# Transformer layer with two attention branches and a 32-expert feed-forward block

A Trainium2 kernel in raw Bass, and a series of changes to it. Each change is traced through the code, then its result is given.

The kernel streams weights through a six-slot SBUF ring, computes two attention branches with a gated merge, and then routes 256 tokens to 4 of 32 experts. The expert loop runs on the sync, tensor, scalar and vector engines at once; a per-expert class `k` selects the passes in `PASSES[k]`, where a pass with `G` groups puts `P // G` token slots on each of `G` row groups. The sum over experts stays in PSUM banks 0 to 3, viewed as `acc4`: bank `c` holds the 256 columns of quarter `c`, token block 0 in its first half and block 1 in its second. Bias matmuls initialise these banks, each expert adds its gated `Y`, and after the loop the scalar engine takes a root mean square and the vector engine scales the sum and adds the residual. Counting semaphores such as `gt_read`, `dn_read`, `s_ready` and `acc_done` order the engines.

## The inputs

The reference program's inputs, by name, type and shape:

~~~text
x: float32 [1, 256, 1024]
c: float32 [1, 1024]
positions: int32 [1, 256]
ada_w: float32 [1, 1024, 6144]
ada_b: float32 [1, 6144]
norm_mix_pre: float32 [1, 1024]
norm_mix_post: float32 [1, 1024]
norm_ffn_pre: float32 [1, 1024]
norm_ffn_post: float32 [1, 1024]
w_in: float32 [1, 1024, 5888]
w_branch_a: float32 [1, 256, 1024]
w_branch_b: float32 [1, 512, 1024]
w_out: float32 [1, 1024, 1024]
w_router: float32 [1, 1024, 32]
b_router: float32 [1, 32]
w_up: float32 [1, 32, 1024, 2048]
b_up: float32 [1, 32, 2048]
w_down: float32 [1, 32, 1024, 1024]
b_down: float32 [1, 32, 1024]
~~~

## The kernel

This version passes the check below. Parts that the changes do not touch are left out, as marked.

~~~python
from contextlib import ExitStack
import numpy as np
import concourse.bass as bass
from concourse import mybir
ALU = mybir.AluOpType
ACT = mybir.ActivationFunctionType
F32 = mybir.dt.float32
I32 = mybir.dt.int32
AX_X = mybir.AxisListType.X
ds = bass.ds
P = 128
D = 1024
KT = D // P
T = 256
TT = T // P
HD = 64
NG, SLOTS = 3, 4
DIL_W = NG * SLOTS * HD
SB_H = 8
SB_W = SB_H * HD
QA, KA, VA = 0, DIL_W, 2 * DIL_W
QB = 3 * DIL_W
KB, VB = QB + SB_W, QB + 2 * SB_W
GA = QB + 3 * SB_W
GB = GA + D
HALF = 8
E = 32
TOPK = 4
F = 1024
FT = F // P
LIMIT, ALPHA = 7.0, 1.702
EPS = 1e-6
SCALE = HD ** -0.5
NEG = -1e30
CW = 512
DQ = D // 4
RING = 6
PASSES = [[(4, 0)], [(2, 0)], [(2, 0), (4, 64)], [(1, 0)],
          [(1, 0), (4, 128)], [(1, 0), (2, 128)], [(1, 0), (1, 128)]]
CLASS_FROM = [33, 65, 97, 129, 161, 193]
NC = len(PASSES)
HALVES = [1, 1, 1, 1, 2, 2, 2]
TURN_BANKS = [[6], [4], [4, 5], [4, 6], [4, 5, 6], [4, 5, 6], [4, 5, 6, 7]]
GATHER_BANKS = [(5, 7), (6, 7), (7, 6), (5, 7), (4, 5), (4, 5), (4, 5)]
EXTRA_BANKS = (4, 5, 6, 4)
DOWN_BANKS = [[[4]], [[5]], [[4], [5]], [[4, 6]], [[4, 5], [6]], [[4, 5], [6]], [[4, 5], [6, 7]]]
MAX_U, MAX_T, MAX_D = 8, 4, 4
TRI = 384
def up_units(k):
    out = []
    for h in range(HALVES[k]):
        bank = 4
        for p, (G, _) in enumerate(PASSES[k]):
            each = 2 * F // HALVES[k] // G
            w = min(CW, each)
            for j in range(each // w):
                cols_ = [h * F + g * each + j * CW for g in range(G)]
                out.append((h, p, bank, w, cols_, h * each // 2 + j * CW // 2))
                bank += 1
    return out
def down_tiles(k, p):
    G = PASSES[k][p][0]
# ... lines 63 to 70 left out
C_ID = 0
C_EPS = C_ID + P
C_SEL = C_EPS + 1
C_FREQ = C_SEL + 1
C_FIRST = C_FREQ + HALF
C_ONE, C_LE, C_GE, C_ST, C_NG, C_IOTA = (C_FIRST + i * P for i in range(6))
C_MASK = C_IOTA + T
C_I32 = C_MASK + NG * P + NG * T
C_I64 = C_I32 + P
C_STACK = C_I64 + P
C_W = C_STACK + E
R_ADAB, R_G = 0, 48
R_C = R_G + 4 * KT
R_N = R_C + KT
# ... lines 85 to 109 left out
def two_pi_parts():
    a = np.float32(6.28125)
    b = np.float32(np.round((2 * np.pi - float(a)) * 2.0 ** 20) / 2.0 ** 20)
    return float(a), float(b), float(np.float32(2 * np.pi - float(a) - float(b)))
class Units:
    def __init__(self, full, free):
        self.full, self.free, self.count, self.place = full, free, [0] * 8, {}
    def add(self, name, bank):
        self.place[name] = (bank, self.count[bank])
        self.count[bank] += 1
    def bank(self, name):
        return self.place[name][0]
    def wait_free(self, eng, name):
        b, n = self.place[name]
        if not isinstance(n, int) or n > 0:
            eng.wait_ge(self.free[b], n)
    def wait_full(self, eng, name):
        b, n = self.place[name]
        eng.wait_ge(self.full[b], n + 1)
    def wait_read(self, eng, name):
        b, n = self.place[name]
        eng.wait_ge(self.free[b], n + 1)
def layer_kernel(nc, a, out):
    ctx = ExitStack()
    with ctx:
        def sb(name, width, dt=F32, rows=P):
            return ctx.enter_context(nc.sbuf_tensor(name, [rows, width], dt))
        def sem(name):
            return ctx.enter_context(nc.semaphore(name))
# ... lines 139 to 165 left out
        def slot(g):
            s = g % RING
            return ring[:, s * KT * CW:(s + 1) * KT * CW]
        def chunk(g, width=CW, kt=KT):
            return slot(g)[:, 0:kt * width].rearrange("p (k n) -> p k n", k=kt)
        x3 = x_res[:, :].rearrange("p (t d) -> p t d", t=TT)
        xn3 = xn[:, :].rearrange("p (t d) -> p t d", t=TT)
        hT3 = hT[:, :].rearrange("p (k t) -> p k t", k=KT)
        def region(at, shape):
            n = int(np.prod(shape))
            v = arena[:, at:at + n]
            if len(shape) == 2:
                v = v.rearrange("p (x y) -> p x y", x=shape[0])
            elif len(shape) == 3:
                v = v.rearrange("p (x y z) -> p x y z", x=shape[0], y=shape[1])
            return v
# ... lines 182 to 187 left out
        prob = xn[:, 0:NG * P + NG * T]
        probT = region(8704, (NG, TRI))
        merged = region(0, (KT, T))
        brw = region(2048, (4, T))
        h2 = region(8192, (TT, D))
        XT = region(2048, (KT, T))
        hid = region(4096, (2, F))
        hidT = region(6144, (2, F))
        Y = hid
        S = region(10240, (TT, T))
        Sg = region(10752, (2, TT * P))
        GT = region(11264, (2, T))
        xw = region(11776, (8, T))
        pick = yaT[:, :].rearrange("p (c m) -> p c m", c=4)
        lg = region(13824, (8, TT * E))
        posm = region(14336, (TT, E + 1))
        gate = region(14336 + 2 * (E + 1), (TT, E + 1))
        top = region(14336 + 4 * (E + 1), (TT, 8))
        posm2 = region(14336 + 4 * (E + 1) + 16, (TT, E + 1))
        posm64 = region(0, (TT, E + 1))
        gT = region(14592, (T,))
        lpT = region(10240, (T,))
        row2 = region(4096, (D,))
        def junk(tt):
            return arena[:, 8192 + tt * D:8192 + (tt + 1) * D]
        diag1 = hT[:, 0:D]
        diag2 = region(2048, (D,))
        psum = ctx.enter_context(nc.psum_tensor("psum", [P, 8 * 512], F32))
        ps = [psum[:, b * 512:(b + 1) * 512] for b in range(8)]
        acc4 = psum[:, 0:4 * 512].rearrange("p (c t n) -> p c t n", c=4, t=TT)
        bank_full = [sem(f"bank_full{b}") for b in range(8)]
        bank_free = [sem(f"bank_free{b}") for b in range(8)]
        slot_full = [sem(f"slot_full{s}") for s in range(RING)]
        ld_cst, ld_rows, ld_x, ld_pos, ld_small = map(sem, (
            "ld_cst", "ld_rows", "ld_x", "ld_pos", "ld_small"))
        xn_ready, ec_ready, silu_ready, ang_ready, rope_ready = map(sem, (
            "xn_ready", "ec_ready", "silu_ready", "ang_ready", "rope_ready"))
        rot_done, pick_ready, sb_na, sb_e, sb_ln = map(sem, (
            "rot_done", "pick_ready", "sb_na", "sb_e", "sb_ln"))
        sb_sp, sb_l, sb_w, dl_max, dl_exp = map(sem, (
            "sb_sp", "sb_l", "sb_w", "dl_max", "dl_exp"))
        dl_p, sig_ready, merged_ready, diag_ready, x1_ready = map(sem, (
            "dl_p", "sig_ready", "merged_ready", "diag_ready", "x1_ready"))
        x1n_ready, sel_ready, lexp_ready, lmax_ready, gate_ready = map(sem, (
            "x1n_ready", "sel_ready", "lexp_ready", "lmax_ready", "gate_ready"))
        cls_ready, s_ready, g_ready, sg_ready = map(sem, (
            "cls_ready", "s_ready", "g_ready", "sg_ready"))
        m_ready, act_ready, acc_done, out_ready, stored = map(sem, (
            "m_ready", "act_ready", "acc_done", "out_ready", "stored"))
        rms_ready, sq_ready = map(sem, (
            "rms_ready", "sq_ready"))
        up_full, up_read, dn_full, dn_read, ht_full, ht_read, gt_full, gt_read, xg_full, xg_read = map(sem, (
            "up_full", "up_read", "dn_full", "dn_read", "ht_full", "ht_read", "gt_full", "gt_read",
            "xg_full", "xg_read"))
        up_tile = [sem(f"up_tile{i}") for i in range(KT)]
        dn_tile = [sem(f"dn_tile{i}") for i in range(FT // 2)]
        up_used, dn_used = sem("up_used"), sem("dn_used")
        xe_full, xe_read = sem("xe_full"), sem("xe_read")
        chain = sem("chain")
        front = []
        where = {}
        def add_chunk(name, src, kt=KT, width=CW):
            where[name] = len(front)
            front.append((src.rearrange("(k p) n -> p k n", p=P), kt, width))
        ada = a["ada_w"][0]
        w_in = a["w_in"][0]
        for m in range(4):
            add_chunk(f"ada{m}", ada[:, m * CW:(m + 1) * CW])
        for name, c0 in (("sbq", QB), ("sbk", KB), ("sbv", VB), ("qk0", 0), ("qk1", CW), ("qk2", 2 * CW), ("va0", VA)):
            add_chunk(name, w_in[:, c0:c0 + CW])
        add_chunk("va1", w_in[:, VA + CW:VA + DIL_W], KT, DIL_W - CW)
        for m in range(4):
            add_chunk(f"gate{m}", w_in[:, GA + m * CW:GA + (m + 1) * CW])
        add_chunk("wa", a["w_branch_a"][0], 2, D)
        add_chunk("wb", a["w_branch_b"][0], 4, D)
        add_chunk("wo0", a["w_out"][0][:, 0:CW])
        for m in range(4, 10):
            add_chunk(f"ada{m}", ada[:, m * CW:(m + 1) * CW])
        add_chunk("wo1", a["w_out"][0][:, CW:D])
        for m in range(10, 12):
            add_chunk(f"ada{m}", ada[:, m * CW:(m + 1) * CW])
        NF = len(front)
        un = Units(bank_full, bank_free)
        un.add("rows", 7)
        for q in range(4):
            un.add(f"hT{q}", q)
        for m in range(4):
            un.add(f"ar{m}", 4 + m % 2)
# ... lines 276 to 328 left out
        def up_weights(kk):
            return slot(NF + kk // 2)[:, kk % 2 * 2 * F:(kk % 2 + 1) * 2 * F]
        def down_weights(kk):
            return slot(NF + 4 + kk // 4)[:, kk % 4 * D:(kk % 4 + 1) * D]
        def by_class(eng, cls, body, tag, root):
            only = [eng.engine]
            nc.br_cmp(cls, 0, f"{tag}_near", f"{tag}_rare1", "IS_EQ", engines=only)
            for k in range(1, NC):
                nc.switch_bb(f"{tag}_rare{k}", parent=root)
                if k < NC - 1:
                    nc.br_cmp(cls, k, f"{tag}_far{k}", f"{tag}_rare{k + 1}", "IS_EQ", engines=only)
                else:
                    nc.br(f"{tag}_far{k}", engines=only)
            with nc.body(f"{tag}_near", parent=root, valid_engines=only):
                body(0)
                nc.br(f"{tag}_done", engines=only)
            nc.switch_bb(f"{tag}_done", parent=root)
            def others():
                for k in range(1, NC):
                    with nc.body(f"{tag}_far{k}", parent=root, valid_engines=only):
                        body(k)
                        nc.br(f"{tag}_done", engines=only)
                    yield k
            return others()
# ... lines 353 to 369 left out
        def _(sp):
            rows = small_rows
            for r, name, count in ((R_C, "c", KT), (R_ADAB, "ada_b", 48), (R_G, "norm_mix_pre", KT),
                                   (R_G + KT, "norm_mix_post", KT), (R_G + 2 * KT, "norm_ffn_pre", KT),
                                   (R_G + 3 * KT, "norm_ffn_post", KT)):
                sp.dma_start(rows[r:r + count, :], a[name][0].rearrange("(k p) -> k p", p=P)).then_inc(ld_rows, 16)
            sp.dma_start(cst[:, 0:C_FIRST], a["cst"][:, 0:C_FIRST]).then_inc(ld_cst, 16)
            sp.dma_start(x3, a["x"][0].rearrange("(t p) d -> p t d", p=P)).then_inc(ld_x, 16)
            for g, (src, kt, width) in enumerate(front):
                if g >= RING:
                    sp.wait_ge(*released[names[g - RING]])
                sp.dma_start(chunk(g, width, kt), src).then_inc(slot_full[g % RING], 16)
            def up_load(e, kk):
                src = a["w_up"][0][ds(e, 1), kk * P:(kk + 1) * P, :]
                sp.dma_start(up_weights(kk), src.rearrange("e p n -> p (e n)")).then_inc(up_tile[kk], 16)
            def down_load(e, j):
                to = slot(NF + 4 + j // 2)[:, j % 2 * 2 * D:(j % 2 + 1) * 2 * D].rearrange("p (k n) -> p k n", k=2)
                src = a["w_down"][0][ds(e, 1), j * 2 * P:(j + 1) * 2 * P, :]
                sp.dma_start(to, src.rearrange("e (k p) n -> p (e k) n", p=P)).then_inc(dn_tile[j], 16)
            for kk in range(KT):
                if kk % 2 == 0:
                    sp.wait_ge(*released[names[NF + kk // 2 - RING]])
                up_load(0, kk)
            for j in range(FT // 2):
                if j % 2 == 0:
                    sp.wait_ge(*released[names[NF + 4 + j // 2 - RING]])
                down_load(0, j)
            with sp.Fori(1, E) as e:
                for kk in range(KT):
                    if kk < KT - 2:
                        sp.wait_ge(up_used, (KT - 2) * e - (KT - 2) + kk + 1)
                    elif kk == KT - 2:
                        sp.wait_ge(up_full, MAX_U * e)
                    up_load(e, kk)
                for j in range(FT // 2):
                    if j < FT // 2 - 1:
                        sp.wait_ge(dn_used, (FT // 2 - 1) * e - (FT // 2 - 1) + j + 1)
                    else:
                        sp.wait_ge(dn_full, MAX_D * e)
                    down_load(e, j)
            for tt in range(TT):
                sp.wait_ge(out_ready, 2 * (tt + 1))
                sp.dma_start(out[0, tt * P:(tt + 1) * P, :], xn3[:, tt, :]).then_inc(stored, 16)
            sp.wait_ge(stored, 16 * TT)
        @block.tensor
        def _(pe):
            def arrived(name):
                g = where[name]
                pe.wait_ge(slot_full[g % RING], 16 * (g // RING + 1))
                return g
            def fill(name, steps):
                un.wait_free(pe, name)
                for s in steps:
                    ins = pe.matmul(s[0], s[1], s[2], start=s[3], stop=s[4], skip_group_check=True)
                ins.then_inc(bank_full[un.bank(name)], 1)
            def turn(name, pairs):
                un.wait_free(pe, name)
                for o, i_, idn in pairs:
                    ins = pe.transpose(o, i_, idn)
                ins.then_inc(bank_full[un.bank(name)], 1)
            def bank(name):
                return ps[un.bank(name)]
            def tok_unit(name, w, tt, width=CW, col=0, last=True, first=True):
                o = bank(name)[:, col:col + width]
                return [(o, hT3[:, k, tt * P:(tt + 1) * P], w[:, k, 0:width], k == 0, k == KT - 1) for k in range(KT)]
# ... lines 435 to 441 left out
            def ada_part(unit, ms, rows_sb):
                def rows(m):
                    name = f"ar{m}"
                    w = chunk(arrived(f"ada{m}"))
                    fill(name, [(bank(name)[32 * (k % 4):32 * (k % 4) + 32, :], silu_rep[:, k * 32:(k + 1) * 32],
                                 w[:, k, :], k < 4, k >= 4) for k in range(KT)])
# ... lines 448 to 457 left out
                for n, m in enumerate(ms):
                    rows(m)
                    if n:
                        columns(n - 1, ms[n - 1])
                columns(len(ms) - 1, ms[-1]).then_inc(bank_full[un.bank(unit)], 1)
            pe.wait_ge(ld_cst, 16)
            pe.wait_ge(ld_rows, 96)
# ... lines 465 to 472 left out
            for n in ("sbq", "sbk"):
                g = arrived(n)
                for m in range(2):
                    steps = chan_unit(f"{n}{m}", chunk(g), 2 * m)
                    if n == "sbq" and m == 0:
                        un.wait_free(pe, "sbq0")
                        for k in range(KT - 1):
                            if k % 2 == 0:
                                un.wait_read(pe, f"hT{k // 2}")
                            pe.matmul(steps[k][0], steps[k][1], steps[k][2], start=k == 0, stop=False,
                                      skip_group_check=True)
# ... lines 484 to 489 left out
            def sb_head(h):
                r = slice(h % 2 * HD, h % 2 * HD + HD)
                return sbT[r, h // 2, :], sbT[r, 4 + h // 2, :]
# ... lines 493 to 541 left out
            def gate_unit(n):
                cname = f"gate{n // 2}"
                g = arrived(cname)
                fill(f"g{n}", chan_unit(f"g{n}", chunk(g), 2 * (n % 2)))
            def dil_head(i, g):
                h = g * SLOTS + i
                r = slice(h % 2 * HD, h % 2 * HD + HD)
                return qkT[r, h // 2, :], qkT[r, 6 + h // 2, :]
# ... lines 550 to 586 left out
            for m in range(KT):
                b = bank(f"br{m}")
                fill(f"br{m}", [(b[:, 0:T], wa[:, k, m * P:(m + 1) * P],
                                        yaT[:, k * T:(k + 1) * T], k == 0, k == 1) for k in range(2)] +
                            [(b[:, T:2 * T], wb[:, k, m * P:(m + 1) * P],
                              ybT[:, k * T:(k + 1) * T], k == 0, k == 3) for k in range(4)])
            def y_unit(tt, dh):
                w = chunk(arrived(f"wo{dh}"))
                n = f"y{tt}{dh}"
                fill(n, [(bank(n)[:, :], merged[:, k, tt * P:(tt + 1) * P], w[:, k, :], k == 0, k == KT - 1)
                         for k in range(KT)])
# ... lines 598 to 600 left out
            ada_part("ada_b", range(4, 10), grow)
            def spread(unit, n, dg, half):
                pe.wait_ge(diag_ready, n)
                fill(unit, [(bank(unit)[:, :], ones, dg[:, half * 512:(half + 1) * 512], True, True)])
# ... lines 605 to 616 left out
            for k in range(KT):
                if k % 2 == 0:
                    un.wait_read(pe, f"h2T{k // 2}")
                ins = pe.matmul(ps[2][E * (k % 4):E * (k % 4 + 1), 0:T], w_router_sb[:, k * E:(k + 1) * E], hT3[:, k, :],
                                start=k < 4, stop=k >= 4, skip_group_check=True)
            ins.then_inc(bank_full[2], 1)
            def turn_back(tt):
                for hf in range(2):
                    n = f"hb{tt}{hf}"
                    turn(n, [(bank(n)[:, k * P:(k + 1) * P], hT3[:, 4 * hf + k, tt * P:(tt + 1) * P], ident)
                             for k in range(4)])
            turn_back(0)
            un.wait_read(pe, "lpart")
            fill("logit", [s for tt in range(TT) for s in
                           [(ps[3][:, tt * E:(tt + 1) * E], lpT[:, tt * P:(tt + 1) * P], cst[:, C_STACK:C_STACK + E],
                             True, False),
                            (ps[3][:, tt * E:(tt + 1) * E], cst[0:1, C_ONE:C_ONE + P], b_router_sb[0:1, :],
                             False, True)]])
            turn_back(1)
            pe.wait_ge(sel_ready, 1)
            sel = lg[:, 2, :]
            fill("rank", [(ps[1][:, 0:E], tri_le, sel[:, 0:E], True, True),
                          (ps[1][:, E:2 * E], ones, sel[:, 0:E], True, False),
                          (ps[1][:, E:2 * E], tri_le, sel[:, E:2 * E], False, True),
                          (ps[1][:, 2 * E:3 * E], ones, sel[:, 0:E], True, False),
                          (ps[1][:, 2 * E:3 * E], ones, sel[:, E:2 * E], False, True)])
            spread("grow2a", 2, diag2, 0)
            spread("grow2b", 2, diag2, 1)
            pe.wait_ge(gate_ready, 1)
            turn("gateT", [(ps[2][0:E, tt * P:(tt + 1) * P], gate[:, tt, 0:E], ident) for tt in range(TT)])
            un.wait_read(pe, "gateT")
            for b in range(4):
                un.wait_free(pe, f"acc{b}")
                for tt in range(TT):
                    pe.matmul(acc4[:, b, tt, :], gT[0:E, tt * P:(tt + 1) * P], b_down_sb[:, b * DQ:(b + 1) * DQ],
                              start=tt == 0, stop=True, skip_group_check=True)
            for n in ("hb00", "hb01", "hb10", "hb11"):
                un.wait_read(pe, n)
            un.wait_read(pe, "grow2a")
            un.wait_read(pe, "grow2b")
            pe.wait_ge(cls_ready, 1)
            def gather(b, q, first, end):
                for i in range(2):
                    for tt in range(TT):
                        ins = pe.matmul(ps[b][:, i * T:i * T + end - first], h2[:, tt, (2 * q + i) * P:(2 * q + i + 1) * P],
                                        S[:, tt, first:end], start=(tt == 0), stop=(tt == 1), skip_group_check=True)
                return ins
            def gathers(banks, i):
                for kk in range(4 * i, 4 * i + 4):
                    for tt in range(TT):
                        ins = pe.matmul(ps[banks[i]][:, kk % 4 * P:(kk % 4 + 1) * P],
                                        h2[:, tt, kk * P:(kk + 1) * P], S[:, tt, 0:P],
                                        start=(tt == 0), stop=(tt == 1), skip_group_check=True)
                ins.then_inc(xg_full, 1)
            pe.wait_ge(s_ready, 1)
            gathers(GATHER_BANKS[-1], 0)
            gathers(GATHER_BANKS[-1], 1)
            def body(e, k):
                passes, units = PASSES[k], up_units(k)
                n_u, n_t, n_d = len(units), len(TURN_BANKS[k]), sum(map(len, DOWN_BANKS[k]))
                two = HALVES[k] == 2
                n = passes[-1][1] + P // passes[-1][0]
                acts = MAX_U * e + MAX_U - n_u
                turns = MAX_T * e + MAX_T - n_t
                for count, missing in ((up_full, MAX_U - n_u), (ht_full, MAX_T - n_t), (dn_full, MAX_D - n_d),
                                       (xe_full, 0 if two else 4)):
                    if missing:
                        pe.sem_inc(count, missing)
# ... lines 685 to 697 left out
                def up_bias(u):
                    _, p, b, w, firsts, _ = units[u]
                    G, _ = passes[p]
                    if b == 7:
                        pe.wait_ge(gt_read, e + 1)
                    for g, c0 in enumerate(firsts):
                        pe.matmul(ps[b][g * P // G:(g + 1) * P // G, 0:w], pick[:, c0 // CW, 0:P // G],
# ... lines 705 to 713 left out
                for h in range(HALVES[k]):
                    mine = [u for u in range(n_u) if units[u][0] == h]
                    release = h == HALVES[k] - 1
                    for u in mine:
                        if h:
                            pe.wait_ge(up_read, acts + u - len(mine) + 1)
                        up_bias(u)
                    last = KT if len(mine) == 1 else KT - 2
                    for kk in range(last):
# ... lines 723 to 728 left out
                        elif release and kk < KT - 2:
                            ins.then_inc(up_used, 1)
                    if last < KT:
                        if h == 0:
# ... lines 733 to 738 left out
                def turn_four(i):
                    at = 0
                    for p, (G, _) in enumerate(passes):
                        blocks = KT // G
                        for c in range(-(-blocks // 4)):
                            if at == i:
                                b = ps[TURN_BANKS[k][i]]
                                lo, hi = 4 * c, min(4 * c + 4, blocks)
                                u = max(u for u in range(n_u) if units[u][1] == p and units[u][5] < hi * P)
                                pe.wait_ge(act_ready, acts + (n_u if two else u + 1))
                                for q in range(lo, hi):
                                    ins = pe.transpose(b[:, (q - lo) * P:(q - lo + 1) * P],
# ... lines 751 to 753 left out
                if not two:
                    pe.wait_ge(s_ready, e + 2)
                    pe.wait_ge(gt_read, e + 1)
                if k == 0 or k == 1:
                    gathers(GATHER_BANKS[k], 0)
# ... lines 759 to 765 left out
                elif k == 3:
# ... lines 767 to 769 left out
                    gathers(GATHER_BANKS[k], 1)
                else:
                    for i in range(n_t):
                        turn_four(i)
                pe.wait_ge(ht_read, MAX_T * e + MAX_T)
                for kk in range(FT):
                    if kk % 2 == 0:
                        pe.wait_ge(dn_tile[kk // 2], 16 * e + 16)
                    for p, (G, _) in enumerate(passes):
                        M, W = P // G, D // G
                        q, of = down_tiles(k, p)[kk]
                        for d, b in enumerate(DOWN_BANKS[k][p]):
                            w = min(W, CW)
                            for g in range(G):
                                ins = pe.matmul(ps[b][g * M:(g + 1) * M, 0:w],
                                                hidT[:, p, q * P + of * M:q * P + (of + 1) * M],
                                                down_weights(kk)[:, g * W + d * CW:g * W + d * CW + w],
                                                start=kk == 0, stop=kk == FT - 1, skip_group_check=True)
                            if kk == FT - 1:
                                ins.then_inc(dn_full, 1)
                    if kk % 2 and kk < FT - 1:
                        ins.then_inc(dn_used, 1)
                pe.wait_ge(dn_read, MAX_D * e + MAX_D)
                for p, (G, _) in enumerate(passes):
                    for q in range(4 // G):
                        for tt in range(TT):
                            for g in range(G):
                                r = slice(g * P // G, (g + 1) * P // G)
                                ins = pe.matmul(acc4[:, g * 4 // G + q, tt, :], GT[r, p, tt * P:(tt + 1) * P],
                                                Y[r, p, q * DQ:(q + 1) * DQ], start=False, stop=True,
                                                skip_group_check=True)
                ins.then_inc(acc_done, 1)
                if two:
                    pe.wait_ge(s_ready, e + 2)
                    gathers(GATHER_BANKS[k], 0)
                    gathers(GATHER_BANKS[k], 1)
            experts(pe, "pe", lambda e, root: [by_class(pe, pe.value_load(cls_i[0:1, ds(e, 1)]), lambda k: body(e, k), "pe", root)])
        @block.scalar
        def _(act):
            for tt in range(TT):
                act.dma_start(pos_i[:, tt:tt + 1], a["positions"][0, tt * P:(tt + 1) * P].rearrange(
                    "(p o) -> p o", o=1)).then_inc(ld_pos, 16)
            act.wait_ge(ld_x, 16)
            n_sq = [0]
            def root_mean_square(src, tt, dst, junk):
                n_sq[0] += 1
                act.activation(junk, src, ACT.Square, accum_out=small[:, dst + tt:dst + tt + 1]).then_inc(sq_ready, 1)
                act.wait_ge(sq_ready, n_sq[0])
                act.activation(small[:, dst + tt:dst + tt + 1], small[:, dst + tt:dst + tt + 1], ACT.Sqrt,
                               scale=1.0 / D, bias=cst[:, C_EPS:C_EPS + 1]).then_inc(rms_ready, 1)
            act.wait_ge(ld_cst, 16)
            for tt in range(TT):
                root_mean_square(x3[:, tt, :], tt, 18, qk[:, tt, 0:D])
            un.wait_read(act, "rows")
            act.activation(small[:, 8:16], cols[:, R_C:R_C + KT], ACT.Exp, scale=-1.0).then_inc(ec_ready, 1)
            act.wait_ge(ang_ready, 1)
            act.activation(rope[:, 4 * 16:6 * 16], rope[:, 2 * 16:4 * 16], ACT.Sin).then_inc(rope_ready, 1)
            def copy_out(name, dst, src=None):
                un.wait_full(act, name)
                b = ps[un.bank(name)]
                ins = act.activation(dst, b[:, :] if src is None else src, ACT.Copy)
                ins.then_inc(bank_free[un.bank(name)], 1)
            def two(ap):
                return ap.rearrange("p a b -> p (a b)")
            def ada_rows(ms, to):
                for m in ms:
                    copy_out(f"ar{m}", to[:, m % 2 * CW:(m % 2 + 1) * CW])
# ... lines 837 to 841 left out
            act.dma_start(b_router_sb[:, :], a["b_router"]).then_inc(ld_small, 16)
            act.dma_start(b_down_sb[:, :], a["b_down"][0]).then_inc(ld_small, 16)
            for m in range(2):
                copy_out(f"sbq{m}", two(sbT[:, 2 * m:2 * m + 2, :]))
# ... lines 846 to 849 left out
            def sb_exp(h):
                act.wait_ge(sb_na, h + 1)
                act.activation(sbw[:, 2 + h % 2, :], sbw[:, h % 2, :], ACT.Exp).then_inc(sb_e, 1)
                act.wait_ge(sb_e, h + 1)
                act.activation(sbw[:, h % 2, :], sbw[:, 2 + h % 2, :], ACT.Ln, bias=1.0).then_inc(sb_ln, 1)
            def sb_weights(h):
                act.wait_ge(sb_l, h + 1)
                act.activation(sbw[:, 4 + h % 2, :], sbw[:, 8 + h % 2, :], ACT.Exp).then_inc(sb_w, 1)
            def sb_copy(p):
                copy_out(f"sbo{p}", ybT[:, p * T:(p + 1) * T], ps[un.bank(f"sbo{p}")][:, 0:T])
# ... lines 860 to 876 left out
            def gate_copy(n):
                copy_out(f"g{n}", two(gates[:, 2 * n:2 * n + 2, :]))
# ... lines 879 to 898 left out
            for tt in range(TT):
                for dh in range(2):
                    un.wait_full(act, f"y{tt}{dh}")
                root_mean_square(psum[:, 2 * tt * 512:(2 * tt + 2) * 512], tt, 38, junk(tt))
                if tt == 1:
                    ada_rows(range(10, 11), row2)
                act.wait_ge(x1_ready, 2 * tt + 2)
                root_mean_square(x3[:, tt, :], tt, 42, junk(tt))
            ada_rows(range(11, 12), row2)
            copy_out("lpart", lpT, ps[2][:, 0:T])
# ... lines 909 to 915 left out
            act.wait_ge(x1_ready, 4)
            copy_out("grow2a", grow[:, 0:512])
            copy_out("grow2b", grow[:, 512:D])
            copy_out("gateT", gT[0:E, :], ps[un.bank("gateT")][0:E, 0:T])
            def extra_out(q, n):
                return act.activation(XT[:, 2 * q:2 * q + 2, P:n],
                                      ps[EXTRA_BANKS[q]][:, :].rearrange("p (i t) -> p i t", i=2)[:, :, 0:n - P],
                                      ACT.Copy)
            def tokens_out(banks, i):
                act.activation(XT[:, 4 * i:4 * i + 4, 0:P], ps[banks[i]][:, :].rearrange("p (k t) -> p k t", k=4),
                               ACT.Copy).then_inc(xg_read, 1)
            act.wait_ge(cls_ready, 1)
            for i in range(2):
                act.wait_ge(xg_full, i + 1)
                tokens_out(GATHER_BANKS[-1], i)
            def body(e, k):
                passes, units = PASSES[k], up_units(k)
                n_u = len(units)
                two = HALVES[k] == 2
                n = passes[-1][1] + P // passes[-1][0]
                act.wait_ge(gt_full, e + 1)
                act.sem_inc(sg_ready, MAX_U - n_u) if n_u < MAX_U else None
                if not two:
                    act.sem_inc(xe_read, 4)
                act.activation(GT[:, 0:len(passes), :],
                               ps[7][:, 0:len(passes) * T].rearrange("p (c t) -> p c t", t=T), ACT.Copy).then_inc(gt_read, 1)
                if two:
                    for q in range(4):
                        act.wait_ge(xe_full, 4 * e + q + 1)
                        extra_out(q, n).then_inc(xe_read, 1)
                for u, (_, _, _, w, _, _) in enumerate(units):
                    act.wait_ge(g_ready, MAX_U * e + MAX_U - n_u + u + 1)
                    act.activation(xw[:, 4 + u % 2, 0:w // 2], xw[:, u % 2, 0:w // 2], ACT.Sigmoid,
                                   scale=ALPHA).then_inc(sg_ready, 1)
                for i in range(2):
                    act.wait_ge(xg_full, 2 * e + i + 3)
                    tokens_out(GATHER_BANKS[k], i)
            experts(act, "act",
                    lambda e, root: [by_class(act, act.value_load(cls_i[0:1, ds(e, 1)]), lambda k: body(e, k), "act", root)])
            act.wait_ge(acc_done, E)
            for tt in range(TT):
                root_mean_square(acc4[:, :, tt, :], tt, 46, junk(tt).rearrange("p (c n) -> p c n", c=4))
        @block.vector
        def _(v):
            n_chain = [0]
            def link(ins):
                n_chain[0] += 1
                ins.then_inc(chain, 1)
                v.wait_ge(chain, n_chain[0])
            def rstd(dst, n):
                v.wait_ge(rms_ready, 2 * n)
                link(v.reciprocal(dst, dst))
            un.wait_full(v, "rows")
            ins = v.tensor_copy(cols[:, :], ps[7][:, 0:R_N])
# ... lines 970 to 1005 left out
            def mod_part(unit, m0, m1):
                un.wait_full(v, unit)
                ins = v.tensor_tensor(mod[:, m0:m1], ps[un.bank(unit)][:, 0:m1 - m0], cols[:, m0:m1], ALU.add)
                ins.then_inc(bank_free[un.bank(unit)], 1)
                un.wait_read(v, unit)
            def scale_cols(dst, m0, gain):
                link(v.scalar_tensor_tensor(out=small[:, dst:dst + KT], in0=mod[:, m0:m0 + KT], scalar=1.0,
                                            in1=cols[:, R_G + gain * KT:R_G + (gain + 1) * KT],
                                            op0=ALU.add, op1=ALU.mult))
            mod_part("ada_a", 0, 16)
            scale_cols(64, 8, 0)
            for q in range(4):
                un.wait_full(v, f"hT{q}")
                for i in range(2):
                    k = 2 * q + i
# ... lines 1021 to 1023 left out
            def blocks(ap):
                return ap[:, 0:P], ap[:, T:TRI]
            def sb_first(h):
# ... lines 1027 to 1033 left out
                v.scalar_tensor_tensor(out=sbw[:, h % 2, :], in0=zs, scalar=-1.0, in1=zs, op0=ALU.mult,
                                       op1=ALU.min).then_inc(sb_na, 1)
                link(v.tensor_scalar(sbw[:, 6 + h % 2, :], zs, 0.0, None, ALU.max))
            def sb_second(h):
# ... lines 1038 to 1044 left out
            def sb_third(h):
                un.wait_full(v, f"c{h}")
                L = sbw[:, 8 + h % 2, :]
# ... lines 1048 to 1135 left out
            for tt in range(TT):
                v.wait_ge(rms_ready, 3 + 2 * tt)
                link(v.reciprocal(small[:, 38 + tt:39 + tt], small[:, 38 + tt:39 + tt]))
                for dh in range(2):
                    n_ = f"y{tt}{dh}"
                    w = xn3[:, tt, dh * 512:(dh + 1) * 512]
                    ins = v.scalar_tensor_tensor(out=w, in0=ps[un.bank(n_)][:, :], scalar=small[:, 38 + tt:39 + tt],
                                                 in1=grow[:, dh * 512:(dh + 1) * 512], op0=ALU.mult, op1=ALU.mult)
                    ins.then_inc(bank_free[un.bank(n_)], 1)
                    un.wait_read(v, n_)
                    r = x3[:, tt, dh * 512:(dh + 1) * 512]
                    link(v.tensor_tensor(r, r, w, ALU.add))
# ... lines 1148 to 1206 left out
            def one_hot(e, k):
                for tt in range(TT):
                    v.tensor_scalar(S[:, tt, :], iota, posm[:, tt, ds(e, 1)], None, ALU.is_equal)
                for p, (G, t0) in enumerate(PASSES[k]):
                    slots = cst[:, {1: C_IOTA, 2: C_I64, 4: C_I32}[G]:][:, 0:P]
                    for tt in range(TT):
                        ins = v.tensor_scalar(Sg[:, p, tt * P:(tt + 1) * P], slots,
                                              {0: posm, 64: posm64, P: posm2}[t0][:, tt, ds(e, 1)],
                                              gate[:, tt, ds(e, 1)], ALU.is_equal, ALU.mult)
                ins.then_inc(s_ready, 1)
            v.wait_ge(cls_ready, 1)
            first = v.value_load(cls_i[0:1, 0:1])
            for k in range(NC):
                with v.If(first == k):
                    one_hot(0, k)
            v.wait_ge(ld_small, 64)
            def body(e, k):
                passes, units = PASSES[k], up_units(k)
                n_u, n_t, n_d = len(units), len(TURN_BANKS[k]), sum(map(len, DOWN_BANKS[k]))
                base = MAX_U * e + MAX_U - n_u
                for count, missing in ((up_read, MAX_U - n_u), (g_ready, MAX_U - n_u), (m_ready, MAX_U - n_u),
                                       (act_ready, MAX_U - n_u), (ht_read, MAX_T - n_t), (dn_read, MAX_D - n_d)):
                    if missing:
                        v.sem_inc(count, missing)
                def clamped(u):
                    _, _, b, w, _, _ = units[u]
                    if u >= 2:
                        v.wait_ge(act_ready, base + u - 1)
                    v.wait_ge(up_full, base + u + 1)
                    two_ = ps[b][:, 0:w].rearrange("p (n two) -> p two n", two=2)
                    v.tensor_scalar(xw[:, u % 2, 0:w // 2], two_[:, 0, :], LIMIT, None, ALU.min).then_inc(g_ready, 1)
                    v.tensor_scalar(xw[:, 2 + u % 2, 0:w // 2], two_[:, 1, :], LIMIT, -LIMIT, ALU.min,
                                    ALU.max).then_inc(up_read, 1)
                def finish(u):
                    _, p, _, w, _, to = units[u]
                    h = w // 2
                    v.wait_ge(sg_ready, base + u + 1)
                    v.tensor_tensor(xw[:, 6 + u % 2, 0:h], xw[:, u % 2, 0:h], xw[:, 4 + u % 2, 0:h],
                                    ALU.mult).then_inc(m_ready, 1)
                    v.wait_ge(m_ready, base + u + 1)
                    v.scalar_tensor_tensor(out=hid[:, p, to:to + h], in0=xw[:, 2 + u % 2, 0:h], scalar=1.0,
                                           in1=xw[:, 6 + u % 2, 0:h], op0=ALU.add, op1=ALU.mult).then_inc(act_ready, 1)
                for u in range(n_u + 1):
                    if u < n_u:
                        clamped(u)
                    if u >= 1:
                        finish(u - 1)
                at = 0
                for p, (G, _) in enumerate(passes):
                    for lo in range(0, KT // G, 4):
                        hi = min(lo + 4, KT // G)
                        v.wait_ge(ht_full, MAX_T * e + MAX_T - n_t + at + 1)
                        v.tensor_copy(hidT[:, p, lo * P:hi * P],
                                      ps[TURN_BANKS[k][at]][:, 0:(hi - lo) * P]).then_inc(ht_read, 1)
                        at += 1
                at = 0
                for p, (G, _) in enumerate(passes):
                    w = min(D // G, CW)
                    for d, b in enumerate(DOWN_BANKS[k][p]):
                        v.wait_ge(dn_full, MAX_D * e + MAX_D - n_d + at + 1)
                        v.tensor_copy(Y[:, p, d * w:(d + 1) * w], ps[b][:, 0:w]).then_inc(dn_read, 1)
                        at += 1
# ... lines 1269 to 1274 left out
                v.wait_ge(gt_full, e + 1)
                v.wait_ge(xe_full, 4 * e + 4)
                following = v.value_load(cls_i[0:1, ds(e + 1, 1)])
                return [by_class(v, following, lambda k: one_hot(e + 1, k), "hot", root),
                        by_class(v, cls, lambda k: body(e, k), "dve", root)]
            experts(v, "dve", expert)
            rstd(small[:, 46:48], 4)
            un.wait_read(v, "grow2a")
            un.wait_read(v, "grow2b")
            for tt in range(TT):
                for dh in range(2):
                    w = xn3[:, tt, dh * 512:(dh + 1) * 512]
                    link(v.scalar_tensor_tensor(out=w.rearrange("p (c n) -> p c n", c=2),
                                                in0=acc4[:, 2 * dh:2 * dh + 2, tt, :], scalar=small[:, 46 + tt:47 + tt],
                                                in1=grow[:, dh * 512:(dh + 1) * 512].rearrange("p (c n) -> p c n", c=2),
                                                op0=ALU.mult, op1=ALU.mult))
                    v.tensor_tensor(w, w, x3[:, tt, dh * 512:(dh + 1) * 512], ALU.add).then_inc(out_ready, 1)
_OUT = (1, T, D)
def kernel(**inputs):
    import concourse.bacc as _bacc
    from concourse.bass_utils import run_bass_kernel_spmd as _run
    nc = _bacc.Bacc("TRN2", target_bir_lowering=False, num_devices=1)
    arrays, a = {}, {}
    for name, value in list(inputs.items()) + [("cst", constants())]:
        v = np.ascontiguousarray(value)
        arrays[f"in_{name}"] = v
        a[name] = nc.dram_tensor(f"in_{name}", v.shape, mybir.dt.from_np(v.dtype), kind="ExternalInput").ap()
    out = nc.dram_tensor("out_0", _OUT, F32, kind="ExternalOutput").ap()
    layer_kernel(nc, a, out)
    r = _run(nc, [arrays], core_ids=[0])
    return r.results[0]["out_0"]
~~~

## The check

Each version is built for the chip and then run in the instruction-level simulator with its race detector on. The run must end, and the outputs must be finite and agree with the reference within bounds. A version can fail by a data race (a PSUM bank conflict among them), a semaphore race, a deadlock, NaN or inf, wrong values, a read of memory that it has not written, or a refusal by the build. The simulator fills memory that was never written with NaN and refuses most reads of bytes that still belong to an earlier tile.

## Change 1, to the kernel above

~~~diff
--- before.py
+++ after.py
@@ -33,7 +33,6 @@
 SCALE = HD ** -0.5
 NEG = -1e30
 CW = 512
-DQ = D // 4
 RING = 6
 PASSES = [[(4, 0)], [(2, 0)], [(2, 0), (4, 64)], [(1, 0)],
           [(1, 0), (4, 128)], [(1, 0), (2, 128)], [(1, 0), (1, 128)]]
@@ -214,7 +213,6 @@
         diag2 = region(2048, (D,))
         psum = ctx.enter_context(nc.psum_tensor("psum", [P, 8 * 512], F32))
         ps = [psum[:, b * 512:(b + 1) * 512] for b in range(8)]
-        acc4 = psum[:, 0:4 * 512].rearrange("p (c t n) -> p c t n", c=4, t=TT)
         bank_full = [sem(f"bank_full{b}") for b in range(8)]
         bank_free = [sem(f"bank_free{b}") for b in range(8)]
         slot_full = [sem(f"slot_full{s}") for s in range(RING)]
@@ -646,10 +644,10 @@
             turn("gateT", [(ps[2][0:E, tt * P:(tt + 1) * P], gate[:, tt, 0:E], ident) for tt in range(TT)])
             un.wait_read(pe, "gateT")
             for b in range(4):
+                tt, dh = b // 2, b % 2
                 un.wait_free(pe, f"acc{b}")
-                for tt in range(TT):
-                    pe.matmul(acc4[:, b, tt, :], gT[0:E, tt * P:(tt + 1) * P], b_down_sb[:, b * DQ:(b + 1) * DQ],
-                              start=tt == 0, stop=True, skip_group_check=True)
+                pe.matmul(ps[b][:, :], gT[0:E, tt * P:(tt + 1) * P], b_down_sb[:, dh * 512:(dh + 1) * 512],
+                          start=True, stop=True, skip_group_check=True)
             for n in ("hb00", "hb01", "hb10", "hb11"):
                 un.wait_read(pe, n)
             un.wait_read(pe, "grow2a")
@@ -791,13 +789,16 @@
                         ins.then_inc(dn_used, 1)
                 pe.wait_ge(dn_read, MAX_D * e + MAX_D)
                 for p, (G, _) in enumerate(passes):
-                    for q in range(4 // G):
-                        for tt in range(TT):
-                            for g in range(G):
-                                r = slice(g * P // G, (g + 1) * P // G)
-                                ins = pe.matmul(acc4[:, g * 4 // G + q, tt, :], GT[r, p, tt * P:(tt + 1) * P],
-                                                Y[r, p, q * DQ:(q + 1) * DQ], start=False, stop=True,
-                                                skip_group_check=True)
+                    W, w = D // G, min(D // G, CW)
+                    for half in range(TT):
+                        for n_ in range(max(G, 2)):
+                            g = n_ // 2 + G // 2 * (n_ % 2) if G > 1 else 0
+                            tt = (n_ // 2 + half) % TT if G == 4 else half
+                            c0 = g * W + (n_ * CW if G == 1 else 0)
+                            r = slice(g * P // G, (g + 1) * P // G)
+                            ins = pe.matmul(ps[2 * tt + c0 // CW][:, c0 % CW:c0 % CW + w],
+                                            GT[r, p, tt * P:(tt + 1) * P], Y[r, p, c0 - g * W:c0 - g * W + w],
+                                            start=False, stop=True, skip_group_check=True)
                 ins.then_inc(acc_done, 1)
                 if two:
                     pe.wait_ge(s_ready, e + 2)
@@ -954,7 +955,7 @@
                     lambda e, root: [by_class(act, act.value_load(cls_i[0:1, ds(e, 1)]), lambda k: body(e, k), "act", root)])
             act.wait_ge(acc_done, E)
             for tt in range(TT):
-                root_mean_square(acc4[:, :, tt, :], tt, 46, junk(tt).rearrange("p (c n) -> p c n", c=4))
+                root_mean_square(psum[:, 2 * tt * 512:(2 * tt + 2) * 512], tt, 46, junk(tt))
         @block.vector
         def _(v):
             n_chain = [0]
@@ -1284,10 +1285,8 @@
             for tt in range(TT):
                 for dh in range(2):
                     w = xn3[:, tt, dh * 512:(dh + 1) * 512]
-                    link(v.scalar_tensor_tensor(out=w.rearrange("p (c n) -> p c n", c=2),
-                                                in0=acc4[:, 2 * dh:2 * dh + 2, tt, :], scalar=small[:, 46 + tt:47 + tt],
-                                                in1=grow[:, dh * 512:(dh + 1) * 512].rearrange("p (c n) -> p c n", c=2),
-                                                op0=ALU.mult, op1=ALU.mult))
+                    link(v.scalar_tensor_tensor(out=w, in0=ps[2 * tt + dh][:, :], scalar=small[:, 46 + tt:47 + tt],
+                                                in1=grow[:, dh * 512:(dh + 1) * 512], op0=ALU.mult, op1=ALU.mult))
                     v.tensor_tensor(w, w, x3[:, tt, dh * 512:(dh + 1) * 512], ALU.add).then_inc(out_ready, 1)
 _OUT = (1, T, D)
 def kernel(**inputs):
~~~

The change moves the expert accumulators from one bank per `DQ` quarter to bank `2 * tt + dh`, reordering the accumulating matmuls and rewriting the bias matmuls and both readers. Two things are to be checked: whether bias, accumulation and both readers agree on which token block and columns each bank holds, and whether neighbouring matmuls on different row groups `r` write different banks.

The bias matmul fills `ps[b]` with block `b // 2` and columns from `(b % 2) * 512`. Expert matmuls target bank `2 * tt + c0 // CW` at `c0 % CW`. The readers take `psum[:, 2 * tt * 512:(2 * tt + 2) * 512]` and `ps[2 * tt + dh]`. All of them put block `tt`, column `c` in bank `2 * tt + c // 512`, so the layout agrees.

For `G == 4`, `half` 0 visits g = 0, 2, 1, 3 with banks 0, 1, 2, 3. `half` 1 visits the same groups with banks 2, 3, 0, 1. Neighbours differ, but bank 2 takes the third matmul from group 1 (rows 32 to 63) and the fifth from group 0 (rows 0 to 31), with no wait between them. "PSUM — Partial Sum Buffer" in the Trainium skill says that different row tiles must not write one bank and quadrant at once and that software must order them.

The 1024 picks average 32 per expert, below `CLASS_FROM[0]` = 33, so class 0 and its `(4, 0)` pass occur. Its fifth matmul races the third on bank 2.

Verdict: it fails with a data race.

Result: the version failed with a data race.

~~~text
PsumBankConflict: PSUM bank conflict (core 0): PE WRITE(psum) and the earlier PE WRITE(psum) both use PSUM bank 2, partitions 0-31, and nothing orders them: the earlier instruction is PE instruction #921 and engine PE is only synchronized with PE instructions through #914. PSUM collision: two Tensor Engine matmuls from different row tiles (stationary operands at SBUF partitions 32 and 0, tiling mode 32x128) write the same PSUM bank quadrant (partitions 0-127 and 0-127) without ordering. The PE array runs different row tiles of one tiling mode concurrently; on trn2 this is NRT error 1004 (PSUM_COLLISION) at 4 or more fp32 columns per matmul and silently wrong sums at 1-2 columns. Order the two with a semaphore wait, or put them on different banks. (neuron-cc's scheduler fences such pairs, in a pass concourse does not run; Tile serializes the accesses to each PSUM bank.)
[cut]
~~~

## Change 2, to the kernel above

~~~diff
--- before.py
+++ after.py
@@ -954,7 +954,7 @@
                     lambda e, root: [by_class(act, act.value_load(cls_i[0:1, ds(e, 1)]), lambda k: body(e, k), "act", root)])
             act.wait_ge(acc_done, E)
             for tt in range(TT):
-                root_mean_square(acc4[:, :, tt, :], tt, 46, junk(tt).rearrange("p (c n) -> p c n", c=4))
+                root_mean_square(psum[:, 2 * tt * 512:(2 * tt + 2) * 512], tt, 46, junk(tt))
         @block.vector
         def _(v):
             n_chain = [0]
~~~

The change makes the last `root_mean_square` calls read two whole banks, `2 * tt` and `2 * tt + 1`, in place of `acc4[:, :, tt, :]`. Two things are to be checked: whether those two banks hold all `D` columns of token block `tt` and nothing of the other block, and whether the flat `junk(tt)` matches the source's shape and covers no live data.

`acc4` cuts each bank as `(c t n)` with `n` of 256: bank `c` holds columns `c * 256` to `c * 256 + 255`, block 0 in the first half and block 1 in the second. The bias and expert matmuls still write through `acc4`. The new read takes banks 0 and 1 for `tt` 0 and banks 2 and 3 for `tt` 1. Partition p therefore sums the squares of columns 0 to 511 of tokens p and 128 + p in the first call, and columns 512 to 1023 of the same two tokens in the second. Neither call covers one token's 1024 columns.

`junk(tt)` is 1024 flat floats, as the source is, so the shapes match. It lies over `h2`, and the scalar engine has already waited on `xg_full` for the last gathers out of `h2`.

The sum lands in `small[:, 46 + tt:47 + tt]`, whose reciprocal scales every column of block `tt` in the final vector loop. Each token is normalised with another token's energy mixed in, so the output is finite and wrong.

Verdict: it gives wrong values.

Result: the version gave wrong values.

~~~text
output 0 (1, 256, 1024): relative error 3.676e-02 (under 2e-2 is asked for); farthest at (0, 156, 736): 3.60670804977417 for 4.879265308380127
~~~

## Change 3, to the kernel above

~~~diff
--- before.py
+++ after.py
@@ -33,7 +33,6 @@
 SCALE = HD ** -0.5
 NEG = -1e30
 CW = 512
-DQ = D // 4
 RING = 6
 PASSES = [[(4, 0)], [(2, 0)], [(2, 0), (4, 64)], [(1, 0)],
           [(1, 0), (4, 128)], [(1, 0), (2, 128)], [(1, 0), (1, 128)]]
@@ -197,6 +196,8 @@
         S = region(10240, (TT, T))
         Sg = region(10752, (2, TT * P))
         GT = region(11264, (2, T))
+        GTg = {4: hT[:, 0:4 * T].rearrange("p (g t) -> p g t", g=4),
+               2: hT[:, 4 * T:6 * T].rearrange("p (g t) -> p g t", g=2)}
         xw = region(11776, (8, T))
         pick = yaT[:, :].rearrange("p (c m) -> p c m", c=4)
         lg = region(13824, (8, TT * E))
@@ -214,7 +215,6 @@
         diag2 = region(2048, (D,))
         psum = ctx.enter_context(nc.psum_tensor("psum", [P, 8 * 512], F32))
         ps = [psum[:, b * 512:(b + 1) * 512] for b in range(8)]
-        acc4 = psum[:, 0:4 * 512].rearrange("p (c t n) -> p c t n", c=4, t=TT)
         bank_full = [sem(f"bank_full{b}") for b in range(8)]
         bank_free = [sem(f"bank_free{b}") for b in range(8)]
         slot_full = [sem(f"slot_full{s}") for s in range(RING)]
@@ -241,7 +241,7 @@
             "xg_full", "xg_read"))
         up_tile = [sem(f"up_tile{i}") for i in range(KT)]
         dn_tile = [sem(f"dn_tile{i}") for i in range(FT // 2)]
-        up_used, dn_used = sem("up_used"), sem("dn_used")
+        up_used, dn_used, gt_zero = sem("up_used"), sem("dn_used"), sem("gt_zero")
         xe_full, xe_read = sem("xe_full"), sem("xe_read")
         chain = sem("chain")
         front = []
@@ -646,10 +646,10 @@
             turn("gateT", [(ps[2][0:E, tt * P:(tt + 1) * P], gate[:, tt, 0:E], ident) for tt in range(TT)])
             un.wait_read(pe, "gateT")
             for b in range(4):
+                tt, dh = b // 2, b % 2
                 un.wait_free(pe, f"acc{b}")
-                for tt in range(TT):
-                    pe.matmul(acc4[:, b, tt, :], gT[0:E, tt * P:(tt + 1) * P], b_down_sb[:, b * DQ:(b + 1) * DQ],
-                              start=tt == 0, stop=True, skip_group_check=True)
+                pe.matmul(ps[b][:, :], gT[0:E, tt * P:(tt + 1) * P], b_down_sb[:, dh * 512:(dh + 1) * 512],
+                          start=True, stop=True, skip_group_check=True)
             for n in ("hb00", "hb01", "hb10", "hb11"):
                 un.wait_read(pe, n)
             un.wait_read(pe, "grow2a")
@@ -791,13 +791,15 @@
                         ins.then_inc(dn_used, 1)
                 pe.wait_ge(dn_read, MAX_D * e + MAX_D)
                 for p, (G, _) in enumerate(passes):
-                    for q in range(4 // G):
+                    W = D // G
+                    for g in range(G):
                         for tt in range(TT):
-                            for g in range(G):
-                                r = slice(g * P // G, (g + 1) * P // G)
-                                ins = pe.matmul(acc4[:, g * 4 // G + q, tt, :], GT[r, p, tt * P:(tt + 1) * P],
-                                                Y[r, p, q * DQ:(q + 1) * DQ], start=False, stop=True,
-                                                skip_group_check=True)
+                            gates_ = (GT[:, p, :] if G == 1 else GTg[G][:, g, :])[:, tt * P:(tt + 1) * P]
+                            for c0 in range(g * W, (g + 1) * W, min(W, CW)):
+                                w = min(W, CW)
+                                ins = pe.matmul(ps[2 * tt + c0 // CW][:, c0 % CW:c0 % CW + w], gates_,
+                                                Y[:, p, c0 - g * W:c0 - g * W + w],
+                                                start=False, stop=True, skip_group_check=True)
                 ins.then_inc(acc_done, 1)
                 if two:
                     pe.wait_ge(s_ready, e + 2)
@@ -928,6 +930,7 @@
             for i in range(2):
                 act.wait_ge(xg_full, i + 1)
                 tokens_out(GATHER_BANKS[-1], i)
+            act.wait_ge(gt_zero, 1)
             def body(e, k):
                 passes, units = PASSES[k], up_units(k)
                 n_u = len(units)
@@ -937,8 +940,12 @@
                 act.sem_inc(sg_ready, MAX_U - n_u) if n_u < MAX_U else None
                 if not two:
                     act.sem_inc(xe_read, 4)
-                act.activation(GT[:, 0:len(passes), :],
-                               ps[7][:, 0:len(passes) * T].rearrange("p (c t) -> p c t", t=T), ACT.Copy).then_inc(gt_read, 1)
+                for p, (G, _) in enumerate(passes):
+                    for g in range(G):
+                        r = slice(g * P // G, (g + 1) * P // G)
+                        ins = act.activation(GT[:, p, :] if G == 1 else GTg[G][r, g, :],
+                                             ps[7][r, p * T:(p + 1) * T], ACT.Copy)
+                ins.then_inc(gt_read, 1)
                 if two:
                     for q in range(4):
                         act.wait_ge(xe_full, 4 * e + q + 1)
@@ -954,7 +961,7 @@
                     lambda e, root: [by_class(act, act.value_load(cls_i[0:1, ds(e, 1)]), lambda k: body(e, k), "act", root)])
             act.wait_ge(acc_done, E)
             for tt in range(TT):
-                root_mean_square(acc4[:, :, tt, :], tt, 46, junk(tt).rearrange("p (c n) -> p c n", c=4))
+                root_mean_square(psum[:, 2 * tt * 512:(2 * tt + 2) * 512], tt, 46, junk(tt))
         @block.vector
         def _(v):
             n_chain = [0]
@@ -1219,6 +1226,8 @@
             for k in range(NC):
                 with v.If(first == k):
                     one_hot(0, k)
+            un.wait_full(v, "hb11")
+            v.memset(hT[:, 0:6 * T], 0.0).then_inc(gt_zero, 1)
             v.wait_ge(ld_small, 64)
             def body(e, k):
                 passes, units = PASSES[k], up_units(k)
@@ -1284,10 +1293,8 @@
             for tt in range(TT):
                 for dh in range(2):
                     w = xn3[:, tt, dh * 512:(dh + 1) * 512]
-                    link(v.scalar_tensor_tensor(out=w.rearrange("p (c n) -> p c n", c=2),
-                                                in0=acc4[:, 2 * dh:2 * dh + 2, tt, :], scalar=small[:, 46 + tt:47 + tt],
-                                                in1=grow[:, dh * 512:(dh + 1) * 512].rearrange("p (c n) -> p c n", c=2),
-                                                op0=ALU.mult, op1=ALU.mult))
+                    link(v.scalar_tensor_tensor(out=w, in0=ps[2 * tt + dh][:, :], scalar=small[:, 46 + tt:47 + tt],
+                                                in1=grow[:, dh * 512:(dh + 1) * 512], op0=ALU.mult, op1=ALU.mult))
                     v.tensor_tensor(w, w, x3[:, tt, dh * 512:(dh + 1) * 512], ALU.add).then_inc(out_ready, 1)
 _OUT = (1, T, D)
 def kernel(**inputs):
~~~

The change regroups the accumulators by token block and contracts all 128 rows, using per-group gate buffers `GTg` in `hT` that are cleared once. Two things are to be checked: whether rows of `GTg[G][:, g, :]` outside group `g` stay zero for every expert and class, and whether the `memset` of `hT` comes after its last other use and before the first `GTg` access.

`GTg[4]` and `GTg[2]` are columns 0 to 1535 of `hT`, exactly what `v.memset(hT[:, 0:6 * T], 0.0)` clears. The scalar copy writes `GTg[G][r, g, :]`, only rows `r`, and renews them for each expert that has a pass with that `G`; no class repeats a `G` above 1. Other rows stay zero, and `Y` is filled on all 128 partitions, so they add nothing. Each expert matmul contracts 128 rows from partition 0, so no two row tiles meet in a bank. Bias, matmuls and readers all use bank `2 * tt + column // 512`.

`turn_back(1)` reads `hT` after the router matmuls, and `hb11` is its last unit. "TensorE: Matmul & The Clock Gate" in the Trainium skill states that matmuls complete in program order, so `un.wait_full(v, "hb11")` puts the memset after those reads. `act.wait_ge(gt_zero, 1)` puts the first copy after the memset. The matmuls follow `dn_read`, reached through sigmoids behind the copies in the scalar engine's strict FIFO. `act.wait_ge(gt_full, e + 1)` precedes these copies as it preceded the one into `GT`.

Verdict: it passes the check.

Result: the version passed the check.

## Change 4, on top of change 3

~~~diff
--- before.py
+++ after.py
@@ -940,12 +940,8 @@
                 act.sem_inc(sg_ready, MAX_U - n_u) if n_u < MAX_U else None
                 if not two:
                     act.sem_inc(xe_read, 4)
-                for p, (G, _) in enumerate(passes):
-                    for g in range(G):
-                        r = slice(g * P // G, (g + 1) * P // G)
-                        ins = act.activation(GT[:, p, :] if G == 1 else GTg[G][r, g, :],
-                                             ps[7][r, p * T:(p + 1) * T], ACT.Copy)
-                ins.then_inc(gt_read, 1)
+                act.activation(GT[:, 0:len(passes), :],
+                               ps[7][:, 0:len(passes) * T].rearrange("p (c t) -> p c t", t=T), ACT.Copy).then_inc(gt_read, 1)
                 if two:
                     for q in range(4):
                         act.wait_ge(xe_full, 4 * e + q + 1)
~~~

The change replaces the scalar engine's per-group copies into `GT` and `GTg` with one copy of all passes into `GT`. Two things are to be checked: whether the buffer each accumulating matmul selects, `GT` or `GTg[G]`, receives the current expert's gates, and whether the `gt_read` increment still follows every write the tensor engine depends on.

The tensor engine picks its gates by `(GT[:, p, :] if G == 1 else GTg[G][:, g, :])`, which the diff leaves alone. The new copy writes `GT[:, 0:len(passes), :]` for every class, so a pass with `G` of 1 gets the current gates. The removed loop held the copies into `GTg[G][r, g, :]`. What `GTg[4]` and `GTg[2]` keep is the zeros of `v.memset(hT[:, 0:6 * T], 0.0)`. Every class but 3 and 6 has a pass with `G` of 2 or 4, and class 0 has only `(4, 0)`. The 1024 picks average 32 per expert, below `CLASS_FROM[0]` = 33, so class 0 occurs. Its matmuls multiply `Y` by zero and add nothing to banks 0 to 3.

`gt_read` still rises once per expert, on the single copy, once the gates of all the expert's passes are in `GT`. The order is intact, but it announces a buffer that those matmuls do not read.

No unwritten byte is read and no access is unordered. The output is finite, yet it lacks every contribution from passes with `G` of 2 or 4.

Verdict: it gives wrong values.

Result: the version gave wrong values.

~~~text
output 0 (1, 256, 1024): relative error 5.656e-01 (under 2e-2 is asked for); farthest at (0, 223, 351): 5.448498249053955 for -3.7833094596862793
~~~

## Change 5, on top of change 3

~~~diff
--- before.py
+++ after.py
@@ -930,7 +930,6 @@
             for i in range(2):
                 act.wait_ge(xg_full, i + 1)
                 tokens_out(GATHER_BANKS[-1], i)
-            act.wait_ge(gt_zero, 1)
             def body(e, k):
                 passes, units = PASSES[k], up_units(k)
                 n_u = len(units)
~~~

The change removes the scalar engine's wait on `gt_zero` before the expert loop. Two things are to be checked: whether the matmuls that read `GTg` remain ordered after the vector engine's `memset` of `hT`, and whether another semaphore orders that `memset` before the scalar engine's first copy into `GTg`.

The matmuls that read `GTg` stand behind `pe.wait_ge(dn_read, MAX_D * e + MAX_D)`. The vector engine completes that count inside `body(e, k)`, behind the `memset` in its strict FIFO. The reads therefore remain ordered after the clearing.

The scalar engine reaches its first copy after `cls_ready`, `xg_full` 1 and 2, and `gt_full` 1. The gathers that raise `xg_full` 1 and 2 wait for `s_ready` 1, raised by the last instruction of `one_hot(0, k)`, which stands before the `memset`. The vector engine itself executes `v.wait_ge(gt_full, e + 1)` ahead of `one_hot(1)` and `body(0)`, so `gt_full` 1 cannot depend on either of those. These signals reach back to `one_hot(0, k)` and stop short of `v.memset(hT[:, 0:6 * T], 0.0)`.

For expert 0, in every class but 3 and 6, the copy into `GTg[G][r, g, :]` and the `memset` write the same columns of `hT` unordered. A `memset` that lands second erases the gates, so the race is real on a chip too.

Verdict: it fails with a data race.

Result: the version failed with a data race.

~~~text
RaceCondition: Single-core race (core 0)
WRITE(hT) without proper synchronization with prior op WRITE(hT) which is DVE instruction #268, but this WRITE is only synchronized with DVE instructions through #267.
Prior Instruction I-3756 : DVE Memset wait:S[bank_full7]>=11 out=[dt.float32@hT_set:[[2048, 128], [1, 1536]]] mode=Const constant=0  update:S[gt_zero]++1
Current Instruction I-2895 : ACT Activation out=[dt.float32@hT_set+1024:[[2048, 64], [1, 256]]] in=[dt.float32@psum_set+3584:[[4096, 64], [1, 256]], 0, 1, 0] func=ActivationFunctionType.Copy 
~~~

## Change 6, to the kernel above

~~~diff
--- before.py
+++ after.py
@@ -791,13 +791,16 @@
                         ins.then_inc(dn_used, 1)
                 pe.wait_ge(dn_read, MAX_D * e + MAX_D)
                 for p, (G, _) in enumerate(passes):
-                    for q in range(4 // G):
-                        for tt in range(TT):
-                            for g in range(G):
-                                r = slice(g * P // G, (g + 1) * P // G)
-                                ins = pe.matmul(acc4[:, g * 4 // G + q, tt, :], GT[r, p, tt * P:(tt + 1) * P],
-                                                Y[r, p, q * DQ:(q + 1) * DQ], start=False, stop=True,
-                                                skip_group_check=True)
+                    W, w = D // G, min(D // G, CW)
+                    for half in range(TT):
+                        for n_ in range(max(G, 2)):
+                            g = n_ // 2 + G // 2 * (n_ % 2) if G > 1 else 0
+                            tt = (n_ // 2 + half) % TT if G == 4 else half
+                            c0 = g * W + (n_ * CW if G == 1 else 0)
+                            r = slice(g * P // G, (g + 1) * P // G)
+                            ins = pe.matmul(ps[2 * tt + c0 // CW][:, c0 % CW:c0 % CW + w],
+                                            GT[r, p, tt * P:(tt + 1) * P], Y[r, p, c0 - g * W:c0 - g * W + w],
+                                            start=False, stop=True, skip_group_check=True)
                 ins.then_inc(acc_done, 1)
                 if two:
                     pe.wait_ge(s_ready, e + 2)
~~~

The change reorders the accumulating expert matmuls and sends their results to bank `2 * tt + c0 // CW` in place of the `acc4` slices. Two things are to be checked: whether neighbouring matmuls on different row groups `r` write different banks, and whether the new targets match the layout in which the bias matmuls, `root_mean_square` and the final vector loop address `acc4`.

For `G == 4`, `W` and `w` are 256. With `half` 0 the loop visits g = 0, 2, 1, 3 with tt = 0, 0, 1, 1, writing banks 0, 1, 2, 3. With `half` 1 it visits the same groups with tt = 1, 1, 0, 0, writing banks 2, 3, 0, 1. Neighbours differ, yet bank 2 is written by the third matmul from rows 32 to 63 and by the fifth from rows 0 to 31, with no wait in the loop. "PSUM — Partial Sum Buffer" in the Trainium skill states that different row tiles writing one bank and quadrant collide unless software orders them. The 1024 picks average 32 per expert, below `CLASS_FROM[0]` = 33, so class 0 with its `(4, 0)` pass runs this loop.

The bias and both readers still use `acc4`, where bank 2 holds columns 512 to 767 of both blocks. The new targets put columns 0 to 511 of block 1 there, a second fault that would give wrong sums.

The readers run only after `acc_done` reaches `E`, so the collision on bank 2 inside an expert is met first.

Verdict: it fails with a data race.

Result: the version failed with a data race.

~~~text
PsumBankConflict: PSUM bank conflict (core 0): PE WRITE(psum) and the earlier PE WRITE(psum) both use PSUM bank 2, partitions 0-31, and nothing orders them: the earlier instruction is PE instruction #925 and engine PE is only synchronized with PE instructions through #918. PSUM collision: two Tensor Engine matmuls from different row tiles (stationary operands at SBUF partitions 32 and 0, tiling mode 32x128) write the same PSUM bank quadrant (partitions 0-127 and 0-127) without ordering. The PE array runs different row tiles of one tiling mode concurrently; on trn2 this is NRT error 1004 (PSUM_COLLISION) at 4 or more fp32 columns per matmul and silently wrong sums at 1-2 columns. Order the two with a semaphore wait, or put them on different banks. (neuron-cc's scheduler fences such pairs, in a pass concourse does not run; Tile serializes the accesses to each PSUM bank.)
[cut]
~~~

## Change 7, to the kernel above

~~~diff
--- before.py
+++ after.py
@@ -1284,10 +1284,8 @@
             for tt in range(TT):
                 for dh in range(2):
                     w = xn3[:, tt, dh * 512:(dh + 1) * 512]
-                    link(v.scalar_tensor_tensor(out=w.rearrange("p (c n) -> p c n", c=2),
-                                                in0=acc4[:, 2 * dh:2 * dh + 2, tt, :], scalar=small[:, 46 + tt:47 + tt],
-                                                in1=grow[:, dh * 512:(dh + 1) * 512].rearrange("p (c n) -> p c n", c=2),
-                                                op0=ALU.mult, op1=ALU.mult))
+                    link(v.scalar_tensor_tensor(out=w, in0=ps[2 * tt + dh][:, :], scalar=small[:, 46 + tt:47 + tt],
+                                                in1=grow[:, dh * 512:(dh + 1) * 512], op0=ALU.mult, op1=ALU.mult))
                     v.tensor_tensor(w, w, x3[:, tt, dh * 512:(dh + 1) * 512], ALU.add).then_inc(out_ready, 1)
 _OUT = (1, T, D)
 def kernel(**inputs):
~~~

The change makes the final vector loop read whole bank `2 * tt + dh` in place of the two-bank slice `acc4[:, 2 * dh:2 * dh + 2, tt, :]`. Two things are to be checked: whether that bank holds columns `dh * 512` to `(dh + 1) * 512` of token block `tt` alone, and whether `small[:, 46 + tt:47 + tt]` and `grow` belong to the values read.

The bias and expert matmuls write through `acc4`, so bank `c` holds columns `c * 256` to `c * 256 + 255`, block 0 in its first half and block 1 in its second. The loop now takes all of bank `2 * tt + dh` for columns `dh * 512` onward of block `tt`. For `tt` 0 and `dh` 0, columns 256 to 511 come from block 1, columns 0 to 255. For `tt` 0 and `dh` 1, bank 1 supplies columns 256 to 511 of block 0 and then of block 1, where columns 512 to 1023 of block 0 belong. For `tt` 1, banks 2 and 3 likewise put block 0 values in their first halves. Two of the eight 256-column pieces are right.

`small[:, 46 + tt:47 + tt]` still comes from `acc4[:, :, tt, :]`, so it is the scale of block `tt`. `grow[:, dh * 512:(dh + 1) * 512]` holds the gains of the output columns. Both fit the destination `w` but not the misplaced values read.

All of banks 0 to 3 is written, so nothing is NaN. Most outputs take the sum of another token or another column, which makes them wrong.

Verdict: it gives wrong values.

Result: the version gave wrong values.

~~~text
output 0 (1, 256, 1024): relative error 5.838e-01 (under 2e-2 is asked for); farthest at (0, 22, 605): 4.6957688331604 for -5.358466148376465
~~~
